# Order in which deferred continuations are emitted within a step of the fused decode-layer kernel

A Trainium2 kernel in Tile, reviewed for correctness before it was run.

## The reference

~~~python
import jax, jax.numpy as jnp
from jax import lax
import numpy as np
D_MODEL = 1024
BATCH = 1
SEQ = 256
DEPTH = 1
DEC_BATCH = 8
DEC_SEQ = 4
PAST_LEN = 1024
PAGE_SIZE = 128
D_PLE = 256
A_GROUPS = 4
A_WIDTH = 128
A_CHUNK = 128
A_DIM = A_GROUPS * A_WIDTH
B_HEADS = 8
B_HEAD_DIM = 64
B_DIM = B_HEADS * B_HEAD_DIM
MOBA_BLOCK = 256
MOBA_TOPK = 3
Q_BLOCK = 64
D_FF = 4 * D_MODEL
IN_DIM = 2 * A_DIM + 3 * B_DIM
EPS = 1e-6
kernel_name = "hymba_gmlp_moba_decode_step"
def rms_norm(x, g):
    xf = x.astype(jnp.float32)
    y = xf * lax.rsqrt(jnp.mean(xf * xf, axis=-1, keepdims=True) + EPS)
    return (y * g.astype(jnp.float32)).astype(x.dtype)
def in_projection(hn, w_in, a_v_norm, q_norm, k_norm):
    z = hn @ w_in
    u, va, q, k, vb = jnp.split(z, [A_DIM, 2 * A_DIM, 2 * A_DIM + B_DIM, 2 * A_DIM + 2 * B_DIM], axis=-1)
    lead = hn.shape[:-1]
    u = jax.nn.gelu(u).reshape(*lead, A_GROUPS, A_WIDTH)
    va = rms_norm(jax.nn.gelu(va).reshape(*lead, A_GROUPS, A_WIDTH), a_v_norm)
    q = rms_norm(q.reshape(*lead, B_HEADS, B_HEAD_DIM), q_norm)
    k = rms_norm(k.reshape(*lead, B_HEADS, B_HEAD_DIM), k_norm)
    vb = vb.reshape(*lead, B_HEADS, B_HEAD_DIM)
    return u, va, q, k, vb
def spatial_gate_prompt(u, va, ws, bs):
    b, s = u.shape[:2]
    nc = s // A_CHUNK
    w = jnp.tril(ws)
    vc = va.reshape(b, nc, A_CHUNK, A_GROUPS, A_WIDTH)
    sg = jnp.einsum('gts,bcsgw->bctgw', w, vc) + bs.T[:, :, None]
    return (u * sg.reshape(b, s, A_GROUPS, A_WIDTH)).reshape(b, s, A_DIM)
def spatial_gate_sample(u, va, ws, bs):
    b, n = u.shape[:2]
    w = jnp.tril(ws)[:, :n, :n]
    sg = jnp.einsum('gts,bsgw->btgw', w, va) + bs[:, :n].T[:, :, None]
    return (u * sg).reshape(b, n, A_DIM)
def to_blocks(x):
    b, l = x.shape[:2]
    nb = -(-l // MOBA_BLOCK)
    x = jnp.pad(x, ((0, 0), (0, nb * MOBA_BLOCK - l), (0, 0), (0, 0)))
    return x.reshape(b, nb, MOBA_BLOCK, B_HEADS, B_HEAD_DIM).transpose(0, 3, 1, 2, 4)
def moba_queries(q, t, kb, vb, kmean):
    b, h, nq, d = q.shape
    nb = kb.shape[2]
    k_sel = min(MOBA_TOPK, nb)
    n_past = t // MOBA_BLOCK
    gate = jnp.einsum('bhqd,bhnd->bhqn', q.astype(jnp.float32), kmean)
    past = jnp.arange(nb)[None, :] < n_past[:, None]
    gate = jnp.where(past[None, None], gate, -jnp.inf)
    _, top = lax.top_k(gate, k_sel)
    own = jnp.broadcast_to(n_past[None, None, :, None], (b, h, nq, 1)).astype(top.dtype)
    sel = jnp.concatenate([top, own], axis=-1)
    slot = jnp.arange(k_sel + 1)
    slot_ok = (slot[None, :] < n_past[:, None]) | (slot[None, :] == k_sel)
    bi = jnp.arange(b)[:, None, None, None]
    hi = jnp.arange(h)[None, :, None, None]
    kg = kb[bi, hi, sel]
    vg = vb[bi, hi, sel]
    pos = sel[..., None] * MOBA_BLOCK + jnp.arange(MOBA_BLOCK)
    mask = slot_ok[None, None, :, :, None] & (pos <= t[None, None, :, None, None])
    s = jnp.einsum('bhqd,bhqnkd->bhqnk', q, kg).astype(jnp.float32) * (d ** -0.5)
    s = jnp.where(mask, s, -jnp.inf)
    p = jax.nn.softmax(s.reshape(b, h, nq, -1), axis=-1).reshape(s.shape).astype(vg.dtype)
    return jnp.einsum('bhqnk,bhqnkd->bhqd', p, vg)
def moba_prompt(q, k, v):
    b, s = q.shape[:2]
    kb, vb = to_blocks(k), to_blocks(v)
    kmean = jnp.mean(kb.astype(jnp.float32), axis=3)
    qt = q.transpose(0, 2, 1, 3)
    nc = s // Q_BLOCK
    def chunk(c):
        start = c * Q_BLOCK
        qc = lax.dynamic_slice_in_dim(qt, start, Q_BLOCK, axis=2)
        t = start + jnp.arange(Q_BLOCK, dtype=jnp.int32)
        return moba_queries(qc, t, kb, vb, kmean)
    o = lax.map(chunk, jnp.arange(nc, dtype=jnp.int32))
    return o.transpose(1, 0, 3, 2, 4).reshape(b, s, B_DIM)
def moba_sample(q, k, v, cache_k, cache_v, page_table):
    db, n = q.shape[:2]
    past_k = cache_k[page_table].reshape(db, -1, B_HEADS, B_HEAD_DIM).astype(k.dtype)
    past_v = cache_v[page_table].reshape(db, -1, B_HEADS, B_HEAD_DIM).astype(v.dtype)
    past_len = past_k.shape[1]
    kb = to_blocks(jnp.concatenate([past_k, k], axis=1))
    vb = to_blocks(jnp.concatenate([past_v, v], axis=1))
    kmean = jnp.mean(kb.astype(jnp.float32), axis=3)
    t = past_len + jnp.arange(n, dtype=jnp.int32)
    o = moba_queries(q.transpose(0, 2, 1, 3), t, kb, vb, kmean)
    return o.transpose(0, 2, 1, 3).reshape(db, n, B_DIM)
def channel_and_ple(h, p, ln2, w_up, w_down, ln3, w_ple_gate, w_ple_proj, ple_norm):
    h = h + jnp.square(jax.nn.relu(rms_norm(h, ln2) @ w_up)) @ w_down
    gate = jax.nn.sigmoid(rms_norm(h, ln3) @ w_ple_gate)
    e = rms_norm(p @ w_ple_proj, ple_norm)
    return h + gate * e
def setup_inputs(seed: int = 0) -> dict:
    key = jax.random.key(seed)
    ks = jax.random.split(key, 24)
    n_pages = PAST_LEN // PAGE_SIZE
    n_used = DEC_BATCH * n_pages
    n_pool = n_used + (n_used + 3) // 4
    f32 = jnp.float32
    nrm = lambda k, shp, sc: jax.random.normal(k, shp, f32) * sc
    gain = lambda k, shp: 1.0 + 0.05 * jax.random.normal(k, shp, f32)
    page_table = jax.random.permutation(ks[6], n_pool)[:n_used].reshape(DEC_BATCH, n_pages).astype(jnp.int32)
    return {
        "x_prompt": nrm(ks[0], (BATCH, SEQ, D_MODEL), 1.0),
        "x_sample": nrm(ks[1], (DEC_BATCH, DEC_SEQ, D_MODEL), 1.0),
        "p_prompt": nrm(ks[2], (DEPTH, BATCH, SEQ, D_PLE), 1.0),
        "p_sample": nrm(ks[3], (DEPTH, DEC_BATCH, DEC_SEQ, D_PLE), 1.0),
        "cache_k": nrm(ks[4], (DEPTH, n_pool, PAGE_SIZE, B_HEADS, B_HEAD_DIM), 1.0),
        "cache_v": nrm(ks[5], (DEPTH, n_pool, PAGE_SIZE, B_HEADS, B_HEAD_DIM), 1.0),
        "page_table": page_table,
        "ln1": gain(ks[7], (DEPTH, D_MODEL)),
        "w_in": nrm(ks[8], (DEPTH, D_MODEL, IN_DIM), D_MODEL ** -0.5),
        "a_v_norm": gain(ks[9], (DEPTH, A_GROUPS, A_WIDTH)),
        "a_ws": nrm(ks[10], (DEPTH, A_GROUPS, A_CHUNK, A_CHUNK), A_CHUNK ** -0.5),
        "a_bs": gain(ks[11], (DEPTH, A_GROUPS, A_CHUNK)),
        "q_norm": gain(ks[12], (DEPTH, B_HEAD_DIM)),
        "k_norm": gain(ks[13], (DEPTH, B_HEAD_DIM)),
        "w_out": nrm(ks[14], (DEPTH, A_DIM + B_DIM, D_MODEL), (A_DIM + B_DIM) ** -0.5),
        "ln2": gain(ks[15], (DEPTH, D_MODEL)),
        "w_up": nrm(ks[16], (DEPTH, D_MODEL, D_FF), D_MODEL ** -0.5),
        "w_down": nrm(ks[17], (DEPTH, D_FF, D_MODEL), D_FF ** -0.5),
        "ln3": gain(ks[18], (DEPTH, D_MODEL)),
        "w_ple_gate": nrm(ks[19], (DEPTH, D_MODEL, D_MODEL), D_MODEL ** -0.5),
        "w_ple_proj": nrm(ks[20], (DEPTH, D_PLE, D_MODEL), D_PLE ** -0.5),
        "ple_norm": gain(ks[21], (DEPTH, D_MODEL)),
    }
def reference(x_prompt, x_sample, p_prompt, p_sample, cache_k, cache_v, page_table,
              ln1, w_in, a_v_norm, a_ws, a_bs, q_norm, k_norm, w_out,
              ln2, w_up, w_down, ln3, w_ple_gate, w_ple_proj, ple_norm):
    hp, hs = x_prompt, x_sample
    kp_l, vp_l, ks_l, vs_l, as_l = [], [], [], [], []
    for i in range(DEPTH):
        u, va, q, k, v = in_projection(rms_norm(hp, ln1[i]), w_in[i], a_v_norm[i], q_norm[i], k_norm[i])
        mix = jnp.concatenate([spatial_gate_prompt(u, va, a_ws[i], a_bs[i]), moba_prompt(q, k, v)], axis=-1)
        hp = channel_and_ple(hp + mix @ w_out[i], p_prompt[i], ln2[i], w_up[i], w_down[i],
                             ln3[i], w_ple_gate[i], w_ple_proj[i], ple_norm[i])
        kp_l.append(k)
        vp_l.append(v)
        u, va, q, k, v = in_projection(rms_norm(hs, ln1[i]), w_in[i], a_v_norm[i], q_norm[i], k_norm[i])
        mix = jnp.concatenate([spatial_gate_sample(u, va, a_ws[i], a_bs[i]),
                               moba_sample(q, k, v, cache_k[i], cache_v[i], page_table)], axis=-1)
        hs = channel_and_ple(hs + mix @ w_out[i], p_sample[i], ln2[i], w_up[i], w_down[i],
                             ln3[i], w_ple_gate[i], w_ple_proj[i], ple_norm[i])
        ks_l.append(k)
        vs_l.append(v)
        as_l.append(va)
    k_prompt_new = jnp.stack(kp_l)
    v_prompt_new = jnp.stack(vp_l)
    k_sample_new = jnp.stack(ks_l)
    v_sample_new = jnp.stack(vs_l)
    state_a_v_sample = jnp.stack(as_l)
    return (hp, hs, k_prompt_new, v_prompt_new, k_sample_new, v_sample_new, state_a_v_sample)
_drawn_inputs = setup_inputs
def setup_inputs(seed=0):
    import zlib
    import numpy as np
    out = dict(_drawn_inputs(seed))
    spreads = {}
    factors = {'a_bs': 2.705, 'q_norm': 8.0, 'ln3': 8.0, 'ple_norm': 3.587}
    for name, (base, spread) in spreads.items():
        noise = np.random.default_rng([zlib.crc32(name.encode()), seed]).standard_normal(out[name].shape)
        drawn = base * np.exp(spread * noise) if base else spread * noise
        out[name] = __import__('jax').numpy.asarray(drawn.astype(out[name].dtype))
    for name, factor in factors.items():
        out[name] = (out[name] * factor).astype(out[name].dtype)
    return out
~~~

## The kernel before

This version deadlocked:

~~~text
DeadlockException: Deadlock detected!
Tile tmp_82_470 (needed by I-473, InstActivation from kernel.py::204) is waiting for a slot of tag 'tmp' of pool 'sb' (bufs=7); all of that tag's slots are held by tmp_69_445, tmp_70_446, tmp_73_453, tmp_74_454, tmp_77_461, tmp_78_462, tmp_81_469.
Tile hi_111_622 (needed by I-623, InstActivation from kernel.py::98) is waiting for a slot of tag 'hi' of pool 'sb' (bufs=3); all of that tag's slots are held by hi_52_342, hi_65_437, hi_99_574.
Tile raw_115_654 (needed by I-655, InstDMACopy from kernel.py::94) is waiting for a slot of tag 'raw' of pool 'sb' (bufs=4); all of that tag's slots are held by raw_109_616, raw_62_388, raw_64_435, raw_86_502.
If the tiles on a line above must be live at the same time, raise bufs= for their tag or give some of them another tag.
  line 778, in kernel: with tile.TileContext(nc) as tc:
~~~

~~~python
from contextlib import ExitStack
import concourse.bass as bass
import concourse.tile as tile
from concourse import mybir
from concourse._compat import with_exitstack
F32 = mybir.dt.float32
F32R = mybir.dt.float32r
I32 = mybir.dt.int32
AF = mybir.ActivationFunctionType
OP = mybir.AluOpType
AX = mybir.AxisListType
N = 288
NP = 256
NS = 32
D = 1024
EPS = 1e-6
SCALE = 0.125
NEG = -1e30
NRAW = 4
NHI = 3
NKV = 4
NTMP = 7
PLE = 24
NWARM = 10
NPOOL = 80
ORDER = (
    "w w m T w w T w w T w w T w w w T w w T w w T w T S A T A T G G T G G T A w w T A w T w T T s P w w w w w w"
).split()
@with_exitstack
def tile_decode_step(ctx: ExitStack, tc: tile.TileContext, w, xT, pT, kT, vP, pt, vec, const, aws, abd, abs_,
                     y_o, k_o, vp_o, vs_o, s_o):
    nc = tc.nc
    pe, act, dve, pool, sp = nc.tensor, nc.scalar, nc.vector, nc.gpsimd, nc.sync
    sb = ctx.enter_context(tc.tile_pool(name="sb", bufs=1))
    ps = ctx.enter_context(tc.tile_pool(name="ps", bufs=1, space=bass.MemoryType.PSUM))
    uid = [0]
    def stile(shape, tag, bufs=1, dt=F32):
        uid[0] += 1
        return sb.tile(shape, dt, name=f"{tag}_{uid[0]}", tag=tag, bufs=bufs)
    def ptile(tag, bufs):
        uid[0] += 1
        return ps.tile([128, 512], F32, name=f"{tag}_{uid[0]}", tag=tag, bufs=bufs)
    def mm_ps():
        return ptile("mm", 3)
    def misc_ps():
        return ptile("misc", 3)
    def s_ps():
        return ptile("S", 2)
    def tmp():
        return stile([128, N], "tmp", NTMP)
    pt_sb = stile([1, 64], "pt", dt=I32)
    vec_sb = stile([128, 38], "vec")
    cst = stile([128, 732], "const")
    aws_sb = stile([128, 4, 128], "aws")
    abd_sb = stile([NS, 4, NS], "abd")
    abs_sb = stile([128, 4, 128], "abs")
    ones = stile([128, 128], "ones")
    eps = stile([128, 1], "eps")
    pool.dma_start(pt_sb, pt)
    dve.tensor_scalar(pt_sb, pt_sb, NPOOL - 1, 0, op0=OP.min, op1=OP.max)
    sp.dma_start(vec_sb, vec)
    dve.memset(ones, 1.0)
    dve.memset(eps, EPS)
    first = stile([128, 1], "first")
    act.activation(first, eps, AF.Abs_reciprocal_sqrt)
    heps = stile([128, 1], "heps")
    dve.memset(heps, -0.5 * EPS)
    ln1 = lambda k: vec_sb[:, k:k + 1]
    ln2 = lambda k: vec_sb[:, 8 + k:9 + k]
    ln3 = lambda k: vec_sb[:, 16 + k:17 + k]
    plen = lambda k: vec_sb[:, 24 + k:25 + k]
    avn = lambda k: vec_sb[:, 32 + k:33 + k]
    qng = vec_sb[:, 36:37]
    kng = vec_sb[:, 37:38]
    ident = cst[:, 0:128]
    cmask = cst[:, 128:384]
    blk = cst[:, 384:512]
    omask = cst[:, 512:576]
    hmask = cst[:, 576:584]
    sel = cst[:, 584:600]
    iota = cst[:, 600:604]
    tri = cst[:, 604:732]
    h = stile([128, 8, N], "h")
    e = stile([128, 8, N], "e")
    Qbd = stile([128, 4 * N], "T6")
    pool.memset(Qbd, 0.0)
    Qb = Qbd[:, :1024].rearrange("p (j b q h) -> p j b q h", j=4, b=8, q=4, h=8)
    NW = w.shape[0]
    raw, hi, lo = {}, {}, {}
    def load_w(c, parts=1):
        raw[c] = stile([128, 1024], "raw", NRAW)
        n = 1024 // parts
        for i in range(parts):
            sp.dma_start(raw[c][:, n * i:n * i + n], w[c][:, n * i:n * i + n])
    def split_hi(c, a=0, b=1024):
        if a == 0:
            hi[c] = stile([128, 1024], "hi", NHI, F32R)
        act.activation(hi[c][:, a:b], raw[c][:, a:b], AF.Copy)
    def split_lo(c, a=0, b=1024):
        if a == 0:
            lo[c] = stile([128, 1024], "lo", NHI, F32R)
        dve.tensor_tensor(lo[c][:, a:b], raw[c][:, a:b], hi[c][:, a:b].bitcast(F32), OP.subtract)
    kvt, pages = {}, {}
    def load_page(t, i):
        if i == 0:
            kvt[t] = stile([128, 4096], "kv", NKV)
        g, kind, n = t // 8, (t // 4) % 2, t % 4
        idx = (4 * g + i // 2) * 8 + 2 * n + i % 2
        if idx // 4 not in pages:
            pages[idx // 4] = nc.values_load_multi_w_load_instructions(
                pt_sb[0:1, idx // 4 * 4:idx // 4 * 4 + 4], (sp.engine,), min_val=0, max_val=NPOOL - 1,
                skip_runtime_bounds_check_because="the table is clamped to the pool on the chip")[1]
        src = (vP if kind else kT)[bass.ds(pages[idx // 4][idx % 4], 1)].rearrange("o p f -> p (o f)")
        sp.dma_start(kvt[t][:, 512 * i:512 * (i + 1)], src)
    loads = []
    cur = {"load": 0, "used": 0, "split": 4, "wn": 0, "pe": 0.0}
    def pump():
        while cur["load"] < len(loads):
            kind, n, i = loads[cur["load"]]
            if n >= (cur["split"] + NRAW if kind == "w" else cur["used"] + NKV):
                return
            if kind == "w":
                load_w(n)
            else:
                load_page(n, i)
            cur["load"] += 1
    pending = []
    def resume(gen):
        r = next(gen, None)
        if r is None:
            return
        if isinstance(r, tuple):
            pending.append([0, 1, cur["pe"] + r[0], gen])
        else:
            pending.append([r, 0 if r else 2, 0.0, gen])
    def due(phase):
        while True:
            q = next((q for q in pending if q[0] == 0 and q[1] == phase and q[2] <= cur["pe"]), None)
            if q is None:
                return
            pending.remove(q)
            resume(q[3])
    def step(unit=None, weights=None):
        if weights is not None:
            cur["wn"] = weights
            while cur["split"] <= weights:
                split_hi(cur["split"])
                split_lo(cur["split"])
                cur["split"] += 1
        ahead = [c for c in range(cur["split"], cur["wn"] + 3) if c in raw]
        for c in ahead:
            split_hi(c)
        for q in pending:
            q[0] = max(q[0] - 1, 0)
        due(0)
        due(1)
        if unit is not None:
            resume(unit)
        for c in ahead:
            split_lo(c)
            cur["split"] = c + 1
        pump()
        due(2)
    def need(*names):
        while any(done.get(k, 0) < n for k, n in names):
            assert pending, names
            for q in list(pending):
                if q in pending:
                    pending.remove(q)
                    resume(q[3])
    def drain():
        while pending:
            for q in pending:
                q[2] = 0.0
            step()
    done = {}
    def finish(name):
        done[name] = done.get(name, 0) + 1
    def mm(out, lhsT, rhs, us, **kw):
        pe.matmul(out, lhsT=lhsT, rhs=rhs, **kw)
        cur["pe"] += us
    def tr(out, src, us=0.11):
        pe.transpose(out, src, ident)
        cur["pe"] += us
    def mm3(out, wh, wl, xh, xl, start, stop):
        cur["pe"] += 0.4
        pe.matmul(out, lhsT=wh, rhs=xh, start=start, stop=False)
        pe.matmul(out, lhsT=wh, rhs=xl, start=False, stop=False)
        pe.matmul(out, lhsT=wl, rhs=xh, start=False, stop=stop)
    def split(dh, dl, src, scale=None):
        if scale is None:
            act.activation(dh, src, AF.Copy)
            dve.tensor_tensor(dl, src, dh.bitcast(F32), OP.subtract)
        else:
            act.activation(dh, src, AF.Copy, scale=scale)
            dve.scalar_tensor_tensor(dl, src, scale, dh.bitcast(F32), OP.mult, OP.subtract)
    def stat(src, lhsT):
        p = misc_ps()
        mm(p[:, :N], lhsT, src, 0.49, start=True, stop=True)
        return p[:, :N]
    def rsqrt_act(ss, count):
        y, v, y2 = tmp(), tmp(), tmp()
        act.activation(y, ss, AF.Abs_reciprocal_sqrt, bias=eps, scale=1.0 / count)
        act.activation(v, ss, AF.Identity, bias=heps, scale=-0.5 / count)
        act.activation(y2, y, AF.Square)
        return y, v, y2
    def rsqrt_dve(r, y, v, y2):
        dve.tensor_tensor(v, v, y2, OP.mult)
        dve.scalar_tensor_tensor(r, v, 1.5, y, OP.add, OP.mult)
    def g_rstd(name, acc):
        t = rsqrt_act(stat(acc, ones), D)
        yield 0
        st[name] = stile([128, N], "rs", 2)
        rsqrt_dve(st[name], *t)
    st = {}
    def k8(c, A, B, p=None):
        p = mm_ps() if p is None else p
        for k in range(8):
            s = slice(128 * k, 128 * k + 128)
            mm3(p[:, :N], hi[c][:, s], lo[c][:, s], A[:, k], B[:, k], k == 0, k == 7)
        return p[:, :N]
    def plan():
        wn, kn = 4, 0
        for op in ORDER:
            if op == "w":
                loads.append(("w", wn, 0))
                wn += 1
            elif op == "T":
                loads.extend(("t", kn, i) for i in range(8))
                kn += 1
        loads.extend(("w", c, 0) for c in range(wn, NW))
    def load_x(eng, a, b):
        eng.dma_start(h[:, a:b], xT[:, a:b])
    load_x(act, 0, 1)
    load_w(0, 2)
    load_x(act, 1, 2)
    load_x(act, 2, 4)
    load_x(act, 4, 6)
    load_w(1, 2)
    load_w(2, 2)
    load_w(3, 2)
    load_x(sp, 6, 8)
    sp.dma_start(cst, const)
    plan()
    Ah = stile([128, 8, N], "Ah", dt=F32R)
    Al = stile([128, 8, N], "Al", dt=F32R)
    sqx = [stile([128, 4, N], "T2"), stile([128, 4, N], "T3")]
    xacc = tmp()
    warm = misc_ps()
    for _ in range(NWARM):
        pe.matmul(warm[:, 0:128], lhsT=ones, rhs=ones, start=True, stop=True)
    qp = [s_ps(), s_ps(), mm_ps(), mm_ps()]
    for c in range(4):
        for i in range(2):
            k = 2 * c + i
            split(Ah[:, k], Al[:, k], h[:, k], ln1(k))
            split_hi(c, 512 * i, 512 * i + 512)
            split_lo(c, 512 * i, 512 * i + 512)
            for j in range(4):
                s = slice(512 * i + 128 * j, 512 * i + 128 * j + 128)
                mm3(qp[j][:, :N], hi[c][:, s], lo[c][:, s], Ah[:, k], Al[:, k], k == 0, k == 7)
        if c % 2:
            act.activation(sqx[c // 2], h[:, 2 * c - 2:2 * c + 2], AF.Square)
    pump()
    dve.tensor_tensor(sqx[0], sqx[0], sqx[1], OP.add)
    dve.tensor_tensor(sqx[0][:, 0:2], sqx[0][:, 0:2], sqx[0][:, 2:4], OP.add)
    dve.tensor_tensor(xacc, sqx[0][:, 0], sqx[0][:, 1], OP.add)
    for _ in g_rstd("r1", xacc):
        pass
    def load_p():
        t = stile([128, 4 * N], "T5")
        p_sb = t[:, :2 * N].rearrange("p (k n) -> p k n", k=2)
        act.dma_start(p_sb, pT)
        t = stile([128, 4 * N], "T6").bitcast(F32R)
        st["p"] = [t[:, 2 * N * i:2 * N * i + 2 * N].rearrange("p (k n) -> p k n", k=2) for i in range(2)]
        split(*st["p"], p_sb)
    def u_ple(c, i):
        ph, pl = st["p"]
        ps = []
        for j in range(4):
            p = mm_ps() if j % 2 else misc_ps()
            ps.append(p)
            for k in range(2):
                s = slice(512 * k + 128 * j, 512 * k + 128 * j + 128)
                mm3(p[:, :N], hi[c][:, s], lo[c][:, s], ph[:, k], pl[:, k], k == 0, k == 1)
            if j % 2:
                if j == 3:
                    yield 1
                for jj in (j - 1, j):
                    act.activation(e[:, 4 * i + jj], ps[jj][:, :N], AF.Copy)
    def g_embed():
        acc = stile([128, N], "acc", 1)
        act.activation(acc, e[:, 0], AF.Square)
        for m in range(1, 8):
            yield 1
            q = tmp()
            act.activation(q, e[:, m], AF.Square)
            dve.tensor_tensor(acc, acc, q, OP.add)
        yield (3.0,)
        t = rsqrt_act(stat(acc, ones), D)
        yield 0
        r = stile([128, N], "rs", 2)
        rsqrt_dve(r, *t)
        for m in range(8):
            yield 1
            dve.scalar_tensor_tensor(e[:, m], e[:, m], plen(m), r, OP.mult, OP.mult)
    def in_tile(c, name, tag):
        j = c % 4
        if j == 0:
            st[name] = stile([128, 4, N], tag)
        return j, st[name][:, j]
    def u_qk(c, name, tag, g):
        p = qp[c][:, :N] if c < 4 else k8(c, Ah, Al)
        yield 1
        j, dst = in_tile(c, name, tag)
        dve.tensor_tensor(dst, p, st["r1"], OP.mult)
        sq = tmp()
        act.activation(sq, dst, AF.Square)
        yield (2.2,)
        t = rsqrt_act(stat(sq, blk), 64)
        yield 0
        r = tmp()
        rsqrt_dve(r, *t)
        dve.scalar_tensor_tensor(dst, dst, g, r, OP.mult, OP.mult)
        finish(name)
        if name == "q":
            for hh in range(2):
                pp = slice(64 * hh, 64 * hh + 64)
                src = dst[pp, NP:N].rearrange("p (b q) -> p b q", b=8)
                if hh:
                    act.activation(Qb[pp, j, :, :, 2 * j + hh], src, AF.Copy)
                else:
                    dve.tensor_copy(Qb[pp, j, :, :, 2 * j + hh], src)
    def nat(src, dst_p, dst_s):
        p = misc_ps()
        for c in range(2):
            tr(p[:, 128 * c:128 * c + 128], src[:, 128 * c:128 * c + 128])
        tr(p[0:NS, 256:384], src[:, NP:N])
        act.activation(dst_p, p[:, 0:256].rearrange("p (c f) -> p c f", c=2), AF.Copy)
        act.activation(dst_s, p[0:NS, 256:384], AF.Copy)
    vn_p = stile([128, 2, 512], "vnp")
    vn_s = stile([NS, 512], "vns")
    def u_v(c):
        p = k8(c, Ah, Al)
        yield 1
        j, dst = in_tile(c, "v", "T4")
        dve.tensor_tensor(dst, p, st["r1"], OP.mult)
        yield (2.0,)
        f = slice(128 * j, 128 * j + 128)
        nat(dst, vn_p[:, :, f], vn_s[:, f])
        finish("v")
    def u_a(c):
        p = k8(c, Ah, Al)
        yield 1
        j, dst = in_tile(c, "a", "T5")
        dve.tensor_tensor(dst, p, st["r1"], OP.mult)
        act.activation(dst, dst, AF.Gelu_apprx_tanh)
        sq = stile([128, 384], "PP" if j < 2 else "PPT", 2)[:, :N]
        act.activation(sq, dst, AF.Square)
        st[f"sq{j}"] = sq
        if j < 3:
            return
        for i in range(2):
            yield (2.5,)
            ts = [rsqrt_act(stat(st[f"sq{j}"], ones), 128) for j in (2 * i, 2 * i + 1)]
            yield 0
            for j in (2 * i, 2 * i + 1):
                r = tmp()
                rsqrt_dve(r, *ts[j % 2])
                dst = st["a"][:, j]
                dve.scalar_tensor_tensor(dst, dst, avn(j), r, OP.mult, OP.mult)
        for j in range(4):
            if j % 2 == 0:
                yield (3.0,)
            t = stile([128, 384], "PP" if j < 2 else "PPT", 2)
            st[f"an{j}"] = t
            nat(st["a"][:, j], t[:, :256].rearrange("p (c f) -> p c f", c=2), t[0:NS, 256:384])
            finish("a")
    def u_u(c):
        p = k8(c, Ah, Al)
        yield 1
        j, dst = in_tile(c, "u", "T1")
        dve.tensor_tensor(dst, p, st["r1"], OP.mult)
        act.activation(dst, dst, AF.Gelu_apprx_tanh)
        finish("u")
    def mix():
        if "m" not in st:
            st["m"] = (stile([128, 8, N], "Ah", dt=F32R), stile([128, 8, N], "Al", dt=F32R))
        return st["m"]
    def u_g(g):
        need(("u", 4), ("a", 4))
        an = st[f"an{g}"]
        p = misc_ps()
        cur["pe"] += 1.0
        for c in range(2):
            pe.matmul(p[:, 128 * c:128 * c + 128], lhsT=an[:, 128 * c:128 * c + 128], rhs=aws_sb[:, g, :],
                      start=True, stop=True)
        pe.matmul(p[:, NP:N], lhsT=an[0:NS, 256:384], rhs=abd_sb[:, g, :], start=True, stop=True)
        yield 1
        Mh, Ml = mix()
        t = tmp()
        dve.tensor_tensor(t[:, :NP].rearrange("p (c t) -> p c t", c=2), p[:, :NP].rearrange("p (c t) -> p c t", c=2),
                          abs_sb[:, g:g + 1, :].to_broadcast([128, 2, 128]), OP.add)
        dve.tensor_tensor(t[:, NP:].rearrange("p (b t) -> p b t", b=8), p[:, NP:N].rearrange("p (b t) -> p b t", b=8),
                          abs_sb[:, g:g + 1, 0:4].to_broadcast([128, 8, 4]), OP.add)
        dve.tensor_tensor(t, t, st["u"][:, g], OP.mult)
        act.activation(Mh[:, g], t, AF.Copy)
        yield 0
        dve.tensor_tensor(Ml[:, g], t, Mh[:, g].bitcast(F32), OP.subtract)
        finish("g")
    def u_A(j):
        qn, kn = st["q"], st["k"]
        need(("q", 4), ("k", 4))
        S = [misc_ps(), misc_ps()]
        for q0, c0, n in ((0, 0, 128), (128, 256, 256)):
            for hh in range(2):
                pp = slice(64 * hh, 64 * hh + 64)
                mm(S[hh][:, c0:c0 + n], qn[pp, j, q0:q0 + 128], kn[pp, j, 0:n], 0.21, start=True, stop=True,
                   tile_position=(64 * hh, 0))
        yield 1
        mx = stile([128, 4], "pmx", 2)
        sm = stile([128, 4], "psm", 2)
        if j % 2:
            t = stile([128, 4 * N], "T5")
            P = [t[:, 0:384], t[:, 384:768]]
        else:
            P = [stile([128, 384], "PP", 2) for _ in range(2)]
        for hh in range(2):
            for i, (a, b) in enumerate(((0, 128), (256, 512))):
                dve.tensor_tensor_reduce(P[hh][:, 128 * i:128 * i + b - a], S[hh][:, a:b], cmask[:, 256 - b + a:], 1.0,
                                         -3e38, OP.add, OP.max, mx[:, 2 * hh + i:2 * hh + i + 1])
        dve.tensor_scalar(mx, mx, -SCALE, None, op0=OP.mult)
        for hh in range(2):
            for i, (a, b) in enumerate(((0, 128), (128, 384))):
                act.activation(P[hh][:, a:b], P[hh][:, a:b], AF.Exp, bias=mx[:, 2 * hh + i:2 * hh + i + 1], scale=SCALE,
                               accum_out=sm[:, 2 * hh + i:2 * hh + i + 1])
        yield 0
        dve.reciprocal(sm, sm)
        for hh in range(2):
            for i, (a, b) in enumerate(((0, 128), (128, 384))):
                dve.tensor_scalar(P[hh][:, a:b], P[hh][:, a:b], sm[:, 2 * hh + i:2 * hh + i + 1], None, op0=OP.mult)
        yield (6.0,)
        if j % 2:
            t = stile([128, 4 * N], "T1")
            PT = [t[:, 0:384], t[:, 384:768]]
        else:
            PT = [stile([128, 384], "PPT", 2) for _ in range(2)]
        for hh in range(2):
            p = misc_ps()
            for c in range(3):
                tr(p[:, 128 * c:128 * c + 128], P[hh][:, 128 * c:128 * c + 128])
            if hh:
                dve.tensor_copy(PT[hh], p[:, 0:384])
            else:
                act.activation(PT[hh], p[:, 0:384], AF.Copy)
        yield (2.0,)
        need(("v", 4), ("a", 4))
        Mh, Ml = mix()
        p = misc_ps()
        for kt, n in ((0, 256), (1, 128)):
            for hh in range(2):
                f = slice(128 * j + 64 * hh, 128 * j + 64 * hh + 64)
                mm(p[64 * hh:64 * hh + 64, 256 - n:256], vn_p[:, kt, f], PT[hh][:, 256 * kt:256 * kt + n], 0.21,
                   start=kt == 0, stop=kt == 1, tile_position=(0, 64 * hh))
        yield 1
        split(Mh[:, 4 + j, :NP], Ml[:, 4 + j, :NP], p[:, 0:256])
        finish("A")
    def u_K(t):
        need(("q", 4))
        g, n = t // 8, t % 4
        kt = kvt[t].rearrange("p (b j c s) -> p b j c s", b=4, j=2, c=4)
        if n % 2 == 0:
            st[f"S{n // 2}"] = s_ps()
        S = st[f"S{n // 2}"]
        c0 = 256 * (n % 2)
        for j in range(4):
            for b in range(4):
                q0 = 256 * j + 128 * g + 32 * b
                pe.matmul(S[32 * b:32 * b + 32, c0:c0 + 256].rearrange("p (j s) -> p j s", j=2),
                          lhsT=Qbd[:, q0:q0 + 32], rhs=kt[:, b, :, j, :],
                          start=j == 0, stop=j == 3, tile_position=(0, 32 * b))
        cur["pe"] += 1.9
        if n == 3:
            need(("k", 4))
            po = misc_ps()
            for j in range(4):
                pe.matmul(po[:, 0:NS], lhsT=Qbd[:, 256 * j + 128 * g:256 * j + 128 * g + 128],
                          rhs=st["k"][:, j, NP:N], start=j == 0, stop=j == 3)
        cur["used"] += 1
        yield 1
        if n == 0:
            st["bs"] = stile([128, 4], "bs", 2)
            st["bm"] = stile([128, 5], "bm", 2)
            st["ow"] = stile([128, NS], "ow", 2)
        bs, bm, ow = st["bs"], st["bm"], st["ow"]
        dve.tensor_reduce(bs[:, n:n + 1], S[:, c0:c0 + 256], AX.X, OP.add)
        dve.tensor_reduce(bm[:, n:n + 1], S[:, c0:c0 + 256], AX.X, OP.max)
        if n < 3:
            return
        S0, S1 = st["S0"], st["S1"]
        dve.tensor_tensor(ow, po[:, 0:NS], omask[:, 32 * g:32 * g + 32], OP.add)
        dve.tensor_reduce(bm[:, 4:5], ow, AX.X, OP.max)
        P = stile([128, 4 * N], "T4" if g else "T5")
        s1 = stile([128, 8], "s1", 2)
        w4 = stile([128, 4], "w4", 2)
        b5 = stile([128, 5], "b5", 2)
        dve.tensor_reduce(s1[:, 0:1], bs, AX.X, OP.min)
        dve.scalar_tensor_tensor(w4, bs, s1[:, 0:1], iota, OP.is_le, OP.mult)
        dve.tensor_reduce(s1[:, 1:2], w4, AX.X, OP.max)
        dve.tensor_scalar(b5[:, 0:4], w4, s1[:, 1:2], NEG, op0=OP.is_equal, op1=OP.mult)
        dve.memset(b5[:, 4:5], 0.0)
        dve.tensor_tensor(bm, bm, b5, OP.add)
        dve.tensor_reduce(s1[:, 2:3], bm, AX.X, OP.max)
        dve.tensor_scalar(b5, b5, s1[:, 2:3], SCALE, op0=OP.subtract, op1=OP.mult)
        sm = stile([128, 5], "sm", 2)
        for n in range(4):
            act.activation(P[:, 256 * n:256 * n + 256], (S0, S1)[n // 2][:, 256 * (n % 2):256 * (n % 2) + 256],
                           AF.Exp, bias=b5[:, n:n + 1], scale=SCALE, accum_out=sm[:, n:n + 1])
        act.activation(P[:, 1024:1056], ow, AF.Exp, bias=b5[:, 4:5], scale=SCALE, accum_out=sm[:, 4:5])
        yield 0
        rs = stile([128, 1], "rsum", 2)
        dve.tensor_reduce(rs, sm, AX.X, OP.add)
        dve.reciprocal(rs, rs)
        st[f"rs{g}"] = rs
        yield (5.5,)
        PT = stile([128, 4 * N], "PT")
        for i in range(2):
            p = misc_ps()
            for c in range(4):
                tr(p[:, 128 * c:128 * c + 128], P[:, 512 * i + 128 * c:512 * i + 128 * c + 128])
            if i:
                dve.tensor_copy(PT[:, 512 * i:512 * i + 512], p)
            else:
                act.activation(PT[:, 512 * i:512 * i + 512], p, AF.Copy)
        p = misc_ps()
        tr(p[0:NS, 0:128], P[:, 1024:1056])
        dve.tensor_copy(PT[0:NS, 1024:1152], p[0:NS, 0:128])
        st[f"PT{g}"] = PT
        finish(f"PT{g}")
    def u_V(t):
        g, n = t // 8, t % 4
        need((f"PT{g}", 1), ("v", 4))
        cur["pe"] += 1.9
        PT, vt = st[f"PT{g}"], kvt[t]
        if n == 0:
            st["O"] = s_ps()
            for b in range(4):
                pe.matmul(st["O"][32 * b:32 * b + 32, :], lhsT=PT[0:NS, 1024 + 32 * b:1056 + 32 * b], rhs=vn_s,
                          start=True, stop=False, tile_position=(0, 32 * b))
        O = st["O"]
        for j in range(2):
            for b in range(4):
                c = 128 * (2 * n + j) + 32 * b
                v0 = 512 * (2 * b + j)
                pe.matmul(O[32 * b:32 * b + 32, :], lhsT=PT[:, c:c + 32], rhs=vt[:, v0:v0 + 512],
                          start=False, stop=n == 3 and j == 1, tile_position=(0, 32 * b))
        cur["used"] += 1
        if n < 3:
            return
        yield 1
        Om = stile([128, 4 * N], "T4")[:, :512]
        dve.scalar_tensor_tensor(Om.rearrange("p (h d) -> p h d", h=8), O.rearrange("p (h d) -> p h d", h=8),
                                 st[f"rs{g}"], hmask[:, :, None].to_broadcast([128, 8, 64]), OP.mult, OP.mult)
        yield (1.6,)
        Mh, Ml = mix()
        p = misc_ps()
        cur["pe"] += 0.9
        for j in range(4):
            pe.matmul(p[:, 16 * j:16 * j + 16], lhsT=Om[:, 128 * j:128 * j + 128], rhs=sel, start=True, stop=True)
        yield 1
        tk = slice(NP + 16 * g, NP + 16 * g + 16)
        split(Mh[:, 4:8, tk], Ml[:, 4:8, tk], p[:, 0:64].rearrange("p (j t) -> p j t", j=4))
        finish("O")
    def u_out(c, half, i):
        need(("g", 4), *((("A", 4), ("O", 2)) if half else ()))
        Mh, Ml = mix()
        P = []
        for jj in range(2):
            p = mm_ps()
            P.append(p)
            for k in range(4):
                s = slice(256 * k + 128 * jj, 256 * k + 128 * jj + 128)
                mm3(p[:, :N], hi[c][:, s], lo[c][:, s], Mh[:, 4 * half + k], Ml[:, 4 * half + k], k == 0, k == 3)
        yield 1
        for jj in range(2):
            m = 2 * i + jj
            dve.tensor_tensor(h[:, m], h[:, m], P[jj][:, :N], OP.add)
            if half:
                if jj == 0:
                    st[f"L{i}"] = stile([128, 4 * N], f"T{i + 1}")
                t = st[f"L{i}"].bitcast(F32R).rearrange("p (k s n) -> p k s n", k=2, s=2)
                residual(m, t[:, jj, 0], t[:, jj, 1], ln2(m))
    def residual(m, dh, dl, g):
        split(dh, dl, h[:, m], g)
        if m == 0:
            st["acc"] = stile([128, N], "acc", 1)
            act.activation(st["acc"], h[:, m], AF.Square)
        else:
            q = tmp()
            act.activation(q, h[:, m], AF.Square)
            dve.tensor_tensor(st["acc"], st["acc"], q, OP.add)
    def mask_aws():
        tc.keep_in_program_order(pool.dma_start(aws_sb, aws))
        tc.keep_in_program_order(pool.dma_start(abd_sb, abd))
        tc.keep_in_program_order(pool.dma_start(abs_sb, abs_.partition_broadcast(128)))
        dve.tensor_tensor(aws_sb, aws_sb, tri[:, None, :].to_broadcast([128, 4, 128]), OP.mult)
        dve.tensor_tensor(abd_sb, abd_sb, tri[0:NS, None, 0:NS].to_broadcast([NS, 4, NS]), OP.mult)
    in_units = (
        lambda c: u_qk(c, "q", "T2", qng), lambda c: u_qk(c, "k", "T3", kng), u_v, u_u, u_a,
    )
    def u_w(c):
        if c < 20:
            return in_units[c // 4](c)
        if PLE <= c < PLE + 2:
            return u_ple(c, c - PLE)
        half, i = divmod(c - 20 - 2 * (c > PLE), 4)
        return u_out(c, half, i)
    for c in range(4):
        resume(u_w(c))
    wn, kn, cnt = 4, 0, {"G": 0, "A": 0}
    for op in ORDER:
        if op == "w":
            step(u_w(wn), wn)
            wn += 1
        elif op == "T":
            step((u_V if (kn // 4) % 2 else u_K)(kn))
            kn += 1
        elif op in "GA":
            step((u_g if op == "G" else u_A)(cnt[op]))
            cnt[op] += 1
        elif op == "-":
            step()
        elif op == "m":
            mask_aws()
        elif op == "P":
            load_p()
        elif op == "s":
            tc.keep_in_program_order(sp.dma_start(s_o, st["a"][:, :, NP:N]))
        elif op == "S":
            for o, t in ((k_o, st["k"]), (vp_o, vn_p), (vs_o, vn_s)):
                tc.keep_in_program_order(sp.dma_start(o, t))
    hid = []
    for s in range(4):
        t = stile([128, 4096], "kv", NKV)
        hid += [t[:, 2 * N * i:2 * N * i + 2 * N] for i in range(7)]
    for nm in ("T5", "T6"):
        t = stile([128, 4 * N], nm)
        hid += [t[:, 2 * N * i:2 * N * i + 2 * N] for i in range(2)]
    hid = [t.bitcast(F32R).rearrange("p (s n) -> p s n", s=2) for t in hid]
    class Parts:
        def __init__(self, s):
            self.s = s
        def __getitem__(self, ix):
            k = ix[1]
            return st[f"L{k // 2}"].bitcast(F32R).rearrange("p (k s n) -> p k s n", k=2, s=2)[:, k % 2, self.s]
    def u_up(c, m):
        if m == 1:
            yield from ()
        p = k8(c, Parts(0), Parts(1))
        yield 2 if m == 0 else 1
        t, r = tmp(), tmp()
        dve.tensor_tensor(t, p, st["r2"], OP.mult)
        dve.scalar_tensor_tensor(r, t, 0.0, t, OP.max, OP.mult)
        act.activation(hid[m][:, 0], r, AF.Copy)
        yield 0
        dve.tensor_tensor(hid[m][:, 1], r, hid[m][:, 0].bitcast(F32), OP.subtract)
    def rstd_at(us, name):
        yield (us,)
        yield from g_rstd(name, st["acc"])
    def u_dn(c, m, kg):
        if kg == 0:
            st["dp"] = mm_ps()
        p = st["dp"]
        for k in range(8):
            s = slice(128 * k, 128 * k + 128)
            x = hid[8 * kg + k]
            mm3(p[:, :N], hi[c][:, s], lo[c][:, s], x[:, 0], x[:, 1], kg == 0 and k == 0, kg == 3 and k == 7)
        if kg < 3:
            return
        yield 1
        dve.tensor_tensor(h[:, m], h[:, m], p[:, :N], OP.add)
        residual(m, Gh[:, m], Gl[:, m], ln3(m))
    def u_gate(c, m):
        p = k8(c, Gh, Gl)
        yield 2 if m == 0 else 1
        t = tmp()
        for n in (slice(0, N),) if m < 7 else (slice(0, N // 2), slice(N // 2, N)):
            dve.tensor_tensor(t[:, n], p[:, n], st["r3"][:, n], OP.mult)
            act.activation(t[:, n], t[:, n], AF.Sigmoid)
        for n in (slice(0, N),) if m < 7 else (slice(0, N // 2), slice(N // 2, N)):
            dve.tensor_tensor(t[:, n], t[:, n], e[:, m, n], OP.mult)
            dve.tensor_tensor(h[:, m, n], t[:, n], h[:, m, n], OP.add)
            sp.dma_start(y_o[:, m, n], h[:, m, n])
    for m in range(32):
        if m == 1:
            resume(rstd_at(0.0, "r2"))
        if m == 4:
            resume(g_embed())
        step(u_up(wn, m), wn)
        wn += 1
    Gh = stile([128, 8, N], "Ah", dt=F32R)
    Gl = stile([128, 8, N], "Al", dt=F32R)
    for m in range(8):
        for kg in range(4):
            step(u_dn(wn, m, kg), wn)
            wn += 1
    for m in range(8):
        if m == 1:
            resume(rstd_at(0.0, "r3"))
        step(u_gate(wn, m), wn)
        wn += 1
    drain()
    in_order(tc, mybir.EngineType.PE)
    in_order(tc, mybir.EngineType.SP)
def in_order(tc, engine):
    found = [i for i in tc.nc.cur_bb.bb.instructions if i.engine == engine]
    for a, b in zip(found, found[1:]):
        tc.add_manual_dep(b, a.name, mybir.DependencyInfo(mybir.DependencyClass.NoSync, mybir.DependencyReason.DATA),
                          reason="in_order")
def _constants():
    import numpy as np
    c = np.zeros((128, 732), np.float32)
    i = np.arange(128)
    c[:, 0:128] = np.eye(128)
    c[:, 256:384] = np.where(i[None, :] <= i[:, None], 0.0, NEG)
    c[:, 384:512] = (i[:, None] // 64 == i[None, :] // 64)
    b4, q = i // 32, (i % 32) // 8
    for g in range(2):
        key = np.arange(32)
        ok = (key[None, :] // 4 == (4 * g + b4)[:, None]) & (key[None, :] % 4 <= q[:, None])
        c[:, 512 + 32 * g:544 + 32 * g] = np.where(ok, 0.0, NEG)
    c[:, 576:584] = (i[:, None] % 8 == np.arange(8)[None, :])
    c[:, 584:600] = (i[:, None] // 8 == np.arange(16)[None, :])
    c[:, 600:604] = np.arange(1, 5)[None, :]
    c[:, 604:732] = (i[None, :] >= i[:, None])
    return c
def kernel(x_prompt, x_sample, p_prompt, p_sample, cache_k, cache_v, page_table,
           ln1, w_in, a_v_norm, a_ws, a_bs, q_norm, k_norm, w_out,
           ln2, w_up, w_down, ln3, w_ple_gate, w_ple_proj, ple_norm):
    import numpy as np
    import concourse.bacc as _bacc
    from concourse.bass_utils import run_bass_kernel_spmd as _run
    A = lambda a: np.asarray(a)
    x = np.concatenate([A(x_prompt).reshape(NP, D), A(x_sample).reshape(NS, D)])
    p = np.concatenate([A(p_prompt).reshape(NP, 256), A(p_sample).reshape(NS, 256)])
    feat = lambda a: a.T.reshape(-1, 128, N).transpose(1, 0, 2)
    def chunks(m, kt, nf):
        a = A(m)
        a = a.reshape(a.shape[0] // (128 * kt), kt, 128, a.shape[1] // nf, nf)
        return a.transpose(3, 0, 2, 1, 4).reshape(-1, 128, 1024)
    wi = A(w_in)[0]
    cols = [wi[:, s:s + 512] for s in (1024, 1536, 2048, 0, 512)]
    wo = A(w_out)[0]
    head = np.concatenate([chunks(cols[0], 2, 512)] + [chunks(c, 8, 128) for c in cols[1:]] + [chunks(wo[:512], 4, 256), chunks(wo[512:], 4, 256)])
    wall = np.concatenate(
        [head[:PLE], chunks(A(w_ple_proj)[0], 2, 512), head[PLE:], chunks(A(w_up)[0], 8, 128),
         chunks(A(w_down)[0], 8, 128), chunks(A(w_ple_gate)[0], 8, 128)])
    kc = A(cache_k)[0].reshape(NPOOL, 128, 4, 2, 64).transpose(0, 3, 4, 2, 1).reshape(NPOOL, 128, 512)
    vc = A(cache_v)[0].reshape(NPOOL, 128, 512)
    c8 = lambda a: A(a).reshape(-1, 128).T
    vec = np.concatenate([c8(ln1), c8(ln2), c8(ln3), c8(ple_norm), A(a_v_norm)[0].T,
                          np.tile(A(q_norm)[0], 2)[:, None], np.tile(A(k_norm)[0], 2)[:, None]], axis=1)
    ws = A(a_ws)[0]
    aws = ws.transpose(2, 0, 1)
    abd = np.zeros((8, 4, 4, 8, 4), np.float32)
    for b in range(8):
        abd[b, :, :, b, :] = ws[:, :4, :4].transpose(2, 0, 1)
    ins = {
        "w": wall, "xT": feat(x), "pT": feat(p), "kT": kc, "vP": vc,
        "pt": A(page_table).reshape(1, 64), "vec": vec, "const": _constants(),
        "aws": aws, "abd": abd.reshape(NS, 4, NS), "abs": A(a_bs)[0],
    }
    ins = {k: np.ascontiguousarray(v) for k, v in ins.items()}
    outs = {"y_o": (128, 8, N), "k_o": (128, 4, N), "vp_o": (128, 2, 512), "vs_o": (NS, 512), "s_o": (128, 4, NS)}
    nc = _bacc.Bacc("TRN2", target_bir_lowering=False, num_devices=1)
    args = [nc.dram_tensor(k, v.shape, mybir.dt.from_np(v.dtype), kind="ExternalInput").ap() for k, v in ins.items()]
    args += [nc.dram_tensor(k, s, F32, kind="ExternalOutput").ap() for k, s in outs.items()]
    with tile.TileContext(nc) as tc:
        tile_decode_step(tc, *args)
    r = _run(nc, [ins], core_ids=[0]).results[0]
    tok = lambda a: np.ascontiguousarray(np.asarray(a).transpose(2, 1, 0).reshape(a.shape[2], -1))
    y, k, s = (tok(r[n]) for n in ("y_o", "k_o", "s_o"))
    vp = np.ascontiguousarray(np.asarray(r["vp_o"]).transpose(1, 0, 2))
    return (y[:NP].reshape(1, NP, D), y[NP:].reshape(8, 4, D),
            k[:NP].reshape(1, 1, NP, 8, 64), vp.reshape(1, 1, NP, 8, 64),
            k[NP:].reshape(1, 8, 4, 8, 64), np.asarray(r["vs_o"]).reshape(1, 8, 4, 8, 64),
            s.reshape(1, 8, 4, 4, 128))
~~~

## The change

Units of work are generators whose later parts are resumed by `due` and `need`, so that PE, ACT and DVE work interleaves. The change runs the phase-2 continuations right after each phase-1 continuation instead of only at the end of the step. The DVE half of an rsqrt then follows its ACT half before the next unit allocates scratch tiles. Four q-norm units falling due together should therefore no longer hold more than the seven `tmp` slots.

~~~diff
--- before.py
+++ after.py
@@ -139,8 +139,10 @@
             if q is None:
                 return
             pending.remove(q)
             resume(q[3])
+            if phase == 1:
+                due(2)
     def step(unit=None, weights=None):
         if weights is not None:
             cur["wn"] = weights
             while cur["split"] <= weights:
~~~

## The check

The check is the build for the chip, then a run in the instruction-level simulator with its race detector on. The run must end, and the outputs must be finite and agree with the reference within bounds. The ways it can end:

A. it passes
B. a data race: two accesses to the same memory (SBUF, PSUM or DRAM) that nothing orders, a PSUM bank conflict among them
C. a semaphore race: a wait that different increments can meet, or an increment or clear that is not ordered with a wait and can change what the wait sees
D. deadlock or hang: instructions wait on each other for ever, whether the build finds the cycle, the simulator stops, or the run times out
E. NaN or inf turns up in an output or on the way
F. wrong values: finite, but they differ from the reference by more than the check allows
G. a read of memory that was never written or still holds another tile's data, or an access out of bounds
H. the build refuses the kernel: no space, an operand or instruction that the hardware rules do not allow, or a check of the builder such as low-precision accumulation
I. the chip stops the program with an error

## The review, before the run

**The reported deadlock.** Counting `uid` by hand reproduces the message's names: `hi_52` is weight chunk 6, `raw_62` is chunk 9, and y/v of q unit 0 are 69/70. In the old order four units each held y and v, and every r came after all of them, so eight tiles competed for seven slots.

In the new order, when q0 is resumed, sq1, sq2, sq3 and the first k sq are live. Adding y, v and y2 makes seven. `dve.tensor_tensor(v, v, y2, OP.mult)` frees y2 before r is first written, so the count stays at seven. Later units need fewer. This deadlock is closed.

**Safe up to about k8.**
- hi/lo: at most three live.
- raw: at most four live, bounded by `cur["split"] + NRAW`.
- kv: at most four live, bounded by `cur["used"] + NKV`.
- mm, S and misc: reads are emitted before each reuse.
- `u_a` takes two rsqrts at once: six tmps, and y2 is freed before r.
- PP: A0's `P` is emitted before the stats that free sq0 and sq1. Those stats need only the third misc slot, so they can overtake.

**Least trusted: the single-buffer T tags around u_A(1).** PE and SP are both pinned to emission order by `in_order`, so a slot wait that crosses them can close a cycle.

T1: `st["u"]` lives in T1 until the fourth `u_g` has run `dve.tensor_tensor(t, t, st["u"][:, g], OP.mult)`. For odd j, `u_A` puts PT in T1. The clock, from zero at the start of `due(1)` in step k8:
- k8: the first pair of a-stats ends at 0.98. A0 is due at 6.98 and the second pair at 3.48. The step ends at 3.78.
- A1: the second stats run and the a transposes are due at 7.76. The step ends at 5.60.
- k9: A1's P is emitted and its transposes are due at 13.5. The step ends at 7.50.
- G0: A0's transposes bring the clock to 8.16, then a-groups 0 and 1 are transposed. `done["a"]` is 2.

`u_g(0)` then calls `need(("u", 4), ("a", 4))` with pending [A1, A0, a]. It forces A1's transposes and T1 copies. It then resumes A0, whose own `need` finishes a-groups 2 and 3 and resumes A1 again. A1's PV matmuls are thus emitted before the matmuls of `u_g(0)`.

On PE, PV(A1) waits for PT in T1. That tile waits for the release of `st["u"]`, which needs all four `u_g` multiplies. Those need PE matmuls placed after PV(A1). This is a closed cycle.

T5: `st["a"]` lives in T5 until op `s`, `sp.dma_start(s_o, st["a"][:, :, NP:N])`. A1's P also takes T5, and its first write is emitted long before `s`. In SP order, `s` comes after the load of page tile 15. That load needs tile 11's kv slot, so it needs the matmuls of `u_K(11)`. Those come on PE after A1's transposes, which read P. This is a second, independent cycle.

PPT and misc: an2 and an3 wait for A0's PPT tiles. A0's PV is emitted after A1's PV, while A1's transpose outputs and the an2/an3 transposes want four misc slots out of three. This adds to the jam.

The edit touches none of these tags. The earlier build stopped before reaching them.

**Other checks.** Generator re-entry is safe, because a running unit is never in `pending`. `r2` and `r3` are set one step before use. The chunk count is 102, as the loops need. The numerics (three-term float32r products and one Newton step after rsqrt) are unchanged. Tile supplies the semaphores and bank ordering.

Chances: A 5%, B 1%, C 0.5%, D 89%, E 0.5%, F 1.5%, G 1%, H 1%, I 0.5%.
Forecast: D.

## The result

The version deadlocked.

~~~text
DeadlockException: Deadlock detected!
Tile T5_243_1509 (needed by I-1510, InstCustomDveAnt from kernel.py::432) is waiting for a slot of tag 'T5' of pool 'sb' (bufs=1); all of that tag's slots are held by T5_184_1187.
Tile kv_268_1654 (needed by I-1655, InstDMACopy from kernel.py::114) is waiting for a slot of tag 'kv' of pool 'sb' (bufs=4); all of that tag's slots are held by kv_193_1279, kv_196_1361, kv_224_1459, kv_244_1535.
Tile hi_294_1801 (needed by I-1802, InstActivation from kernel.py::98) is waiting for a slot of tag 'hi' of pool 'sb' (bufs=3); all of that tag's slots are held by hi_199_1377, hi_200_1379, hi_285_1751.
If the tiles on a line above must be live at the same time, raise bufs= for their tag or give some of them another tag.
  line 780, in kernel: with tile.TileContext(nc) as tc:
~~~

## The repair

A later version passed the same check. Against the failing version:

~~~diff
--- before.py
+++ after.py
@@ -23,8 +23,9 @@
 PLE = 24
 NWARM = 10
 NPOOL = 80
+W_POOL = 32
 ORDER = (
-    "w w m T w w T w w T w w T w w w T w w T w w T w T S A T A T G G T G G T A w w T A w T w T T s P w w w w w w"
+    "r w w w l w T w w T w w T w w T w w m w T w w T w T A T S G G T A s G G T w T w A T A w P w T T w T w T w w w w"
 ).split()
 @with_exitstack
 def tile_decode_step(ctx: ExitStack, tc: tile.TileContext, w, xT, pT, kT, vP, pt, vec, const, aws, abd, abs_,
@@ -81,7 +82,7 @@
     iota = cst[:, 600:604]
     tri = cst[:, 604:732]
     h = stile([128, 8, N], "h")
-    e = stile([128, 8, N], "e")
+    early = stile([128, 8 * N], "e")
     Qbd = stile([128, 4 * N], "T6")
     pool.memset(Qbd, 0.0)
     Qb = Qbd[:, :1024].rearrange("p (j b q h) -> p j b q h", j=4, b=8, q=4, h=8)
@@ -91,7 +92,7 @@
         raw[c] = stile([128, 1024], "raw", NRAW)
         n = 1024 // parts
         for i in range(parts):
-            sp.dma_start(raw[c][:, n * i:n * i + n], w[c][:, n * i:n * i + n])
+            (pool if 6 <= c < W_POOL else sp).dma_start(raw[c][:, n * i:n * i + n], w[c][:, n * i:n * i + n])
     def split_hi(c, a=0, b=1024):
         if a == 0:
             hi[c] = stile([128, 1024], "hi", NHI, F32R)
@@ -112,18 +113,14 @@
                 skip_runtime_bounds_check_because="the table is clamped to the pool on the chip")[1]
         src = (vP if kind else kT)[bass.ds(pages[idx // 4][idx % 4], 1)].rearrange("o p f -> p (o f)")
         sp.dma_start(kvt[t][:, 512 * i:512 * (i + 1)], src)
-    loads = []
-    cur = {"load": 0, "used": 0, "split": 4, "wn": 0, "pe": 0.0}
+    cur = {"w": 4, "page": 0, "used": 0, "split": 4, "wn": 0, "pe": 0.0}
     def pump():
-        while cur["load"] < len(loads):
-            kind, n, i = loads[cur["load"]]
-            if n >= (cur["split"] + NRAW if kind == "w" else cur["used"] + NKV):
-                return
-            if kind == "w":
-                load_w(n)
-            else:
-                load_page(n, i)
-            cur["load"] += 1
+        while cur["w"] < min(cur["split"] + NRAW, NW):
+            load_w(cur["w"])
+            cur["w"] += 1
+        while cur["page"] < min(8 * (cur["used"] + NKV), 128):
+            load_page(*divmod(cur["page"], 8))
+            cur["page"] += 1
     pending = []
     def resume(gen):
         r = next(gen, None)
@@ -163,8 +160,10 @@
             cur["split"] = c + 1
         pump()
         due(2)
+    def lacks(*names):
+        return any(done.get(k, 0) < n for k, n in names)
     def need(*names):
-        while any(done.get(k, 0) < n for k, n in names):
+        while lacks(*names):
             assert pending, names
             for q in list(pending):
                 if q in pending:
@@ -221,16 +220,6 @@
             s = slice(128 * k, 128 * k + 128)
             mm3(p[:, :N], hi[c][:, s], lo[c][:, s], A[:, k], B[:, k], k == 0, k == 7)
         return p[:, :N]
-    def plan():
-        wn, kn = 4, 0
-        for op in ORDER:
-            if op == "w":
-                loads.append(("w", wn, 0))
-                wn += 1
-            elif op == "T":
-                loads.extend(("t", kn, i) for i in range(8))
-                kn += 1
-        loads.extend(("w", c, 0) for c in range(wn, NW))
     def load_x(eng, a, b):
         eng.dma_start(h[:, a:b], xT[:, a:b])
     load_x(act, 0, 1)
@@ -243,7 +232,6 @@
     load_w(3, 2)
     load_x(sp, 6, 8)
     sp.dma_start(cst, const)
-    plan()
     Ah = stile([128, 8, N], "Ah", dt=F32R)
     Al = stile([128, 8, N], "Al", dt=F32R)
     sqx = [stile([128, 4, N], "T2"), stile([128, 4, N], "T3")]
@@ -267,8 +255,6 @@
     dve.tensor_tensor(sqx[0], sqx[0], sqx[1], OP.add)
     dve.tensor_tensor(sqx[0][:, 0:2], sqx[0][:, 0:2], sqx[0][:, 2:4], OP.add)
     dve.tensor_tensor(xacc, sqx[0][:, 0], sqx[0][:, 1], OP.add)
-    for _ in g_rstd("r1", xacc):
-        pass
     def load_p():
         t = stile([128, 4 * N], "T5")
         p_sb = t[:, :2 * N].rearrange("p (k n) -> p k n", k=2)
@@ -288,10 +274,14 @@
             if j % 2:
                 if j == 3:
                     yield 1
+                if "e" not in st:
+                    st["e"] = stile([128, 8, N], "e")
+                e = st["e"]
                 for jj in (j - 1, j):
                     act.activation(e[:, 4 * i + jj], ps[jj][:, :N], AF.Copy)
     def g_embed():
         acc = stile([128, N], "acc", 1)
+        e = st["e"]
         act.activation(acc, e[:, 0], AF.Square)
         for m in range(1, 8):
             yield 1
@@ -308,17 +298,18 @@
             dve.scalar_tensor_tensor(e[:, m], e[:, m], plen(m), r, OP.mult, OP.mult)
     def in_tile(c, name, tag):
         j = c % 4
+        finish("in")
         if j == 0:
             st[name] = stile([128, 4, N], tag)
         return j, st[name][:, j]
     def u_qk(c, name, tag, g):
-        p = qp[c][:, :N] if c < 4 else k8(c, Ah, Al)
+        p = qp[c][:, :N] if c < 4 else k8(c, Ah, Al, misc_ps() if c == 5 else None)
         yield 1
         j, dst = in_tile(c, name, tag)
         dve.tensor_tensor(dst, p, st["r1"], OP.mult)
         sq = tmp()
         act.activation(sq, dst, AF.Square)
-        yield (2.2,)
+        yield (3.3 if c < 2 else 6.4 if c < 4 else 6,)
         t = rsqrt_act(stat(sq, blk), 64)
         yield 0
         r = tmp()
@@ -354,10 +345,10 @@
     def u_a(c):
         p = k8(c, Ah, Al)
         yield 1
-        j, dst = in_tile(c, "a", "T5")
+        j, dst = in_tile(c, "a", "T1")
         dve.tensor_tensor(dst, p, st["r1"], OP.mult)
         act.activation(dst, dst, AF.Gelu_apprx_tanh)
-        sq = stile([128, 384], "PP" if j < 2 else "PPT", 2)[:, :N]
+        sq = early[:, 384 * j:384 * j + N]
         act.activation(sq, dst, AF.Square)
         st[f"sq{j}"] = sq
         if j < 3:
@@ -374,14 +365,14 @@
         for j in range(4):
             if j % 2 == 0:
                 yield (3.0,)
-            t = stile([128, 384], "PP" if j < 2 else "PPT", 2)
+            t = early[:, 384 * j:384 * j + 384]
             st[f"an{j}"] = t
             nat(st["a"][:, j], t[:, :256].rearrange("p (c f) -> p c f", c=2), t[0:NS, 256:384])
             finish("a")
     def u_u(c):
         p = k8(c, Ah, Al)
         yield 1
-        j, dst = in_tile(c, "u", "T1")
+        j, dst = in_tile(c, "u", "T5")
         dve.tensor_tensor(dst, p, st["r1"], OP.mult)
         act.activation(dst, dst, AF.Gelu_apprx_tanh)
         finish("u")
@@ -423,8 +414,7 @@
         mx = stile([128, 4], "pmx", 2)
         sm = stile([128, 4], "psm", 2)
         if j % 2:
-            t = stile([128, 4 * N], "T5")
-            P = [t[:, 0:384], t[:, 384:768]]
+            P = [early[:, 1536:1920], early[:, 1920:2304]]
         else:
             P = [stile([128, 384], "PP", 2) for _ in range(2)]
         for hh in range(2):
@@ -442,11 +432,7 @@
             for i, (a, b) in enumerate(((0, 128), (128, 384))):
                 dve.tensor_scalar(P[hh][:, a:b], P[hh][:, a:b], sm[:, 2 * hh + i:2 * hh + i + 1], None, op0=OP.mult)
         yield (6.0,)
-        if j % 2:
-            t = stile([128, 4 * N], "T1")
-            PT = [t[:, 0:384], t[:, 384:768]]
-        else:
-            PT = [stile([128, 384], "PPT", 2) for _ in range(2)]
+        PT = [stile([128, 384], "PPT", 4) for _ in range(2)]
         for hh in range(2):
             p = misc_ps()
             for c in range(3):
@@ -456,7 +442,8 @@
             else:
                 act.activation(PT[hh], p[:, 0:384], AF.Copy)
         yield (2.0,)
-        need(("v", 4), ("a", 4))
+        while lacks(("v", 4), ("in", 20)):
+            yield (1.0,)
         Mh, Ml = mix()
         p = misc_ps()
         for kt, n in ((0, 256), (1, 128)):
@@ -524,7 +511,7 @@
         dve.tensor_reduce(rs, sm, AX.X, OP.add)
         dve.reciprocal(rs, rs)
         st[f"rs{g}"] = rs
-        yield (5.5,)
+        yield (2.5,)
         PT = stile([128, 4 * N], "PT")
         for i in range(2):
             p = misc_ps()
@@ -602,13 +589,10 @@
             act.activation(q, h[:, m], AF.Square)
             dve.tensor_tensor(st["acc"], st["acc"], q, OP.add)
     def mask_aws():
-        tc.keep_in_program_order(pool.dma_start(aws_sb, aws))
-        tc.keep_in_program_order(pool.dma_start(abd_sb, abd))
-        tc.keep_in_program_order(pool.dma_start(abs_sb, abs_.partition_broadcast(128)))
         dve.tensor_tensor(aws_sb, aws_sb, tri[:, None, :].to_broadcast([128, 4, 128]), OP.mult)
         dve.tensor_tensor(abd_sb, abd_sb, tri[0:NS, None, 0:NS].to_broadcast([NS, 4, NS]), OP.mult)
     in_units = (
-        lambda c: u_qk(c, "q", "T2", qng), lambda c: u_qk(c, "k", "T3", kng), u_v, u_u, u_a,
+        lambda c: u_qk(c, "q", "T2", qng), lambda c: u_qk(c, "k", "T3", kng), u_v, u_a, u_u,
     )
     def u_w(c):
         if c < 20:
@@ -617,8 +601,6 @@
             return u_ple(c, c - PLE)
         half, i = divmod(c - 20 - 2 * (c > PLE), 4)
         return u_out(c, half, i)
-    for c in range(4):
-        resume(u_w(c))
     wn, kn, cnt = 4, 0, {"G": 0, "A": 0}
     for op in ORDER:
         if op == "w":
@@ -632,6 +614,14 @@
             cnt[op] += 1
         elif op == "-":
             step()
+        elif op == "r":
+            for _ in g_rstd("r1", xacc):
+                pass
+            for c in range(4):
+                resume(u_w(c))
+        elif op == "l":
+            for o, t in ((aws_sb, aws), (abd_sb, abd), (abs_sb, abs_.partition_broadcast(128))):
+                tc.keep_in_program_order(act.dma_start(o, t))
         elif op == "m":
             mask_aws()
         elif op == "P":
@@ -690,7 +680,7 @@
             dve.tensor_tensor(t[:, n], p[:, n], st["r3"][:, n], OP.mult)
             act.activation(t[:, n], t[:, n], AF.Sigmoid)
         for n in (slice(0, N),) if m < 7 else (slice(0, N // 2), slice(N // 2, N)):
-            dve.tensor_tensor(t[:, n], t[:, n], e[:, m, n], OP.mult)
+            dve.tensor_tensor(t[:, n], t[:, n], st["e"][:, m, n], OP.mult)
             dve.tensor_tensor(h[:, m, n], t[:, n], h[:, m, n], OP.add)
             sp.dma_start(y_o[:, m, n], h[:, m, n])
     for m in range(32):
@@ -751,7 +741,7 @@
         a = a.reshape(a.shape[0] // (128 * kt), kt, 128, a.shape[1] // nf, nf)
         return a.transpose(3, 0, 2, 1, 4).reshape(-1, 128, 1024)
     wi = A(w_in)[0]
-    cols = [wi[:, s:s + 512] for s in (1024, 1536, 2048, 0, 512)]
+    cols = [wi[:, s:s + 512] for s in (1024, 1536, 2048, 512, 0)]
     wo = A(w_out)[0]
     head = np.concatenate([chunks(cols[0], 2, 512)] + [chunks(c, 8, 128) for c in cols[1:]] + [chunks(wo[:512], 4, 256), chunks(wo[512:], 4, 256)])
     wall = np.concatenate(
~~~

## Which parts matter

Each of these was run through the same check:

- only the part of the repair at lines 291 to 321 (from `for jj in (j - 1, j):`) of the failing version: deadlocked, as before
- only the part of the repair at lines 611 to 754 (from `lambda c: u_qk(c, "q", "T2", qng), lambda c: u_qk(c, "k", "T3", kng), `) of the failing version: was refused by the build ("AssertionError: (('q', 4),) /   line 160, in step: resume(unit) /   line 129, in resume: r = next(gen, None)")
- the repair without its part at lines 357 to 427 (from `j, dst = in_tile(c, "a", "T5")`) of the failing version: was refused by the build ("AssertionError: In a pool, same tags must have the same bufs, align_bytes and offset, but bufs 4 != 2 or align_bytes 32 != 32 or offset None != None for PPT /   line 139, in due: resume(q[3]) /   line 126, in resume: r = next(gen, None)")
- the repair without its part at lines 445 to 607 (from `if j % 2:`) of the failing version: passed the check

## Why

**The fault.** Two odd-`j` tiles in `u_A` borrow single-buffer slots whose current owner is still read later in code order. The tool stopped on the first, `t = stile([128, 4 * N], "T5")`.

**Which tiles.** Counting `uid` through the steps reproduces the printed names.
- `T5_184` is `st["a"]`, created in the step of page tile 5.
- `hi_199` and `hi_200` are chunks 20 and 21, split ahead in step A0.
- `T5_243` is A1's `P`, created in `due(0)` of the step of page tile 9.
- The four kv holders are page tiles 10 to 13. `kv_268` is page tile 14.
- `hi_285` and `hi_294` are chunks 22 and 23.

**Order of events.** A1's `P` is first written (line 432) in the step of page tile 9. `st["a"]` still has readers emitted after that: its `nat` transposes and the op `s`, `sp.dma_start(s_o, st["a"][:, :, NP:N])`. So the waiter comes first in code order and the holder's release comes later. `in_order` pins PE and SP, and this closes the loop in two ways.

1. **Through PE.** `u_g(0)` calls `need(("u", 4), ("a", 4))` when two groups of `a` are done and pending is [A1, A0, a]. It emits A1's transposes of `P` first, and `nat` of groups 2 and 3 after them. Those `nat` transposes must run before T5 is released, but they stand behind PE transposes that wait for `P`.
2. **Through SP.** `s` follows the load of tile 14. That load needs tile 10's kv slot, so it needs `u_K(10)`. Those matmuls stand on PE behind A1's transposes.

The kv line shows the blocked load of the second route. The hi line is a consequence: chunk 23 needs a slot that chunk 20's `u_out` matmuls would free, and they are also behind the blocked PE instruction.

**The edit itself.** Adding `due(2)` after phase 1 changes neither the tags nor the slot counts of these tiles, though it shifts when some continuations that use them are emitted. The `tmp` line of the earlier message is gone, so the edit dealt with that deadlock and the build reached the next one.

**What the repair does.** In lines 357 to 427, `P = [early[:, 1536:1920], early[:, 1920:2304]]` takes `P` out of T5. The same part moves `st["a"]` to T1 and `st["u"]` to T5, and puts the squares and `an` tiles in `early`. `ORDER` now places `s` directly after A1. `P` is emitted one step later, so by code order `s` now comes before it. These changes alter lifetimes and order, so they remove the cycle and do not hide it.

**What the runs decide.**
- The repair without lines 445 to 607 passes. So moving `PT` to four PPT buffers, replacing `need` by the `lacks` loop, the 2.5 delay and dropping the three loads from `mask_aws` are not needed beside the rest.
- Lines 291 to 321 alone (the `e` and delay changes, `finish("in")` and a misc slot for chunk 5) still deadlock.
- Lines 611 to 754 alone fail because the `r` op is missing from `ORDER`. This says nothing about the deadlock.
- The repair without lines 357 to 427 is refused over PPT, `bufs 4 != 2`. This also does not test the deadlock.

**Not settled.** No run isolates the `P` move from the new `ORDER` or from the separate weight and page queues in `pump`. No run shows whether `ORDER` alone would do.

A second cycle follows from code order. A1's `PT` takes T1 while `st["u"]` holds it, and A1's PV matmuls precede those of `u_g(0)` on PE. The message does not list T1, because `PT`'s copies wait for the blocked transposes. Moving only `P` in the failing version would therefore probably leave a deadlock (not run).

## On a chip

The build raised `DeadlockException` inside `with tile.TileContext(nc) as tc:`, so no program reached a chip. The loop is one of real dependencies and fixed engine order, and the Trainium skill's "Debugging Trainium Hangs" gives unsatisfiable dependencies as a usual cause of kernel hangs. That such a program would hang on a chip is an inference, not run.

## The review in hindsight

The forecast was right, and the step that matches the message's first line was comparing A1's `P` in T5 with the late op `s`, together with the PE and SP pinning. The clock that found `done["a"]` at 2 when `u_g(0)` calls `need` also holds up: the tile count from `kv_244` to `kv_268` fits that order exactly.

Three points differ from the message or could have gone further.
- It presented T1 first and T5 as "a second, independent cycle". Both cycles follow from the code order, but the tool stopped on T5, and T1's wait lies behind it, since `PT` is written only after the transposes of `P`.
- It named "the load of page tile 15", which needs tile 11's slot. That route holds, but the first blocked load is tile 14, which needs tile 10's slot and `u_K(10)`.
- It noted that groups 2 and 3 of `a` are transposed after A1's transposes, but did not use this for T5. That alone closes the loop on PE, without `s`.

The remark that PPT and misc "adds to the jam" is supported by no line of the message.

## What to carry to other kernels

When a tile borrows a single-buffer tag, list every reader of the current owner, output DMAs included, and check that all are emitted before the borrower's first write, or at least that none emitted later waits on that write through data, a slot or the pinned order of an engine. If an engine is pinned to emission order, follow each slot wait through that order, because one late store or transpose can close a cycle. When an edit clears one slot deadlock, check the remaining tags too: here the build went on and stopped at T5.
